# A change to a kernel

A Trainium2 kernel in Tile for eight cores. Each change is traced through the code before it is run; then its result is given, and at the end why.

## The inputs

From the reference program:

~~~python
D_MODEL = 1024
BATCH = 1
SEQ = 1024
DEPTH = 1
D_A = 1024
N_HEADS = 4
HEAD_DIM = D_A // N_HEADS
QK_CONV = 4
CHUNK = 64
D_B = 1024
DW_K = 31
EPS = 1e-6
SPLIT_SIZES = (D_A, D_A, D_A, D_A, N_HEADS, N_HEADS, D_A,
               2 * D_B, D_B,
               D_MODEL, D_MODEL)
N_PROJ = int(sum(SPLIT_SIZES))
SPLIT_POINTS = tuple(int(s) for s in np.cumsum(SPLIT_SIZES)[:-1])
kernel_name = "hybrid_mlstm_conformer_conv_gated_merge"
_first_inputs = setup_float32
_narrow_inputs = setup_float32
_drawn_inputs = setup_float32
def setup_float32(seed: int = 0) -> dict:
    key = jax.random.key(0)
    ks = jax.random.split(key, 16)
    L = DEPTH
    nrm = lambda k, shape, scale: jax.random.normal(k, shape, jnp.float32) * scale
    f_bias = jnp.tile(jnp.linspace(3.0, 6.0, N_HEADS, dtype=jnp.float32), (L, 1))
    b_if = jnp.concatenate([nrm(ks[3], (L, N_HEADS), 0.1),
                            f_bias + nrm(ks[4], (L, N_HEADS), 0.1)], axis=-1)
    return {
        "x": nrm(ks[0], (BATCH, SEQ, D_MODEL), 1.0),
        "norm_g": 1.0 + nrm(ks[1], (L, D_MODEL), 0.02),
        "w_in": nrm(ks[2], (L, D_MODEL, N_PROJ), D_MODEL ** -0.5),
        "b_if": b_if,
        "conv_qk_w": nrm(ks[5], (L, QK_CONV, 2 * D_A), QK_CONV ** -0.5),
        "conv_qk_b": nrm(ks[6], (L, 2 * D_A), 0.02),
        "mhn_g": 1.0 + nrm(ks[7], (L, D_A), 0.02),
        "dw_w": nrm(ks[8], (L, DW_K, D_B), DW_K ** -0.5),
        "dw_b": nrm(ks[9], (L, D_B), 0.02),
        "ln_g": 1.0 + nrm(ks[10], (L, D_B), 0.02),
        "ln_b": nrm(ks[11], (L, D_B), 0.02),
        "w_pa": nrm(ks[12], (L, D_A, D_MODEL), D_A ** -0.5),
        "w_pb": nrm(ks[13], (L, D_B, D_MODEL), D_B ** -0.5),
        "w_out": nrm(ks[14], (L, D_MODEL, D_MODEL), D_MODEL ** -0.5),
        "final_g": 1.0 + nrm(ks[15], (D_MODEL,), 0.02),
    }
def setup_float32(seed=0):
    import zlib
    import numpy as np
    out = dict(_first_inputs(seed))
    spreads = {}
    factors = {'norm_g': 5.851,
     'conv_qk_b': 200.0,
     'mhn_g': 140.405,
     'dw_b': 7.698,
     'ln_g': 133.176,
     'ln_b': 126.552,
     'final_g': 23.367}
    for name, (base, spread) in spreads.items():
        noise = np.random.default_rng([zlib.crc32(name.encode()), seed]).standard_normal(out[name].shape)
        drawn = base * np.exp(spread * noise) if base else spread * noise
        out[name] = __import__('jax').numpy.asarray(drawn.astype(out[name].dtype))
    for name, factor in factors.items():
        out[name] = (out[name] * factor).astype(out[name].dtype)
    return out
def setup_float32(seed=0):
    out = dict(_narrow_inputs(seed))
    wider = {'mhn_g': 4.65, 'ln_g': 4.65, 'ln_b': 4.67, 'final_g': 3.21}
    for name, times in wider.items():
        mean = out[name].mean()
        out[name] = (mean + times * (out[name] - mean)).astype(out[name].dtype)
    return out
def setup_float32(seed=0):
    import zlib
    import numpy as np
    out = dict(_drawn_inputs(seed))
    spreads = {}
    factors = {}
    for name, (base, spread) in spreads.items():
        noise = np.random.default_rng([zlib.crc32(name.encode()), seed]).standard_normal(out[name].shape)
        drawn = base * np.exp(spread * noise) if base else spread * noise
        out[name] = __import__('jax').numpy.asarray(drawn.astype(out[name].dtype))
    for name, factor in factors.items():
        out[name] = (out[name] * factor).astype(out[name].dtype)
    return out
def setup_inputs():
    return {k: jnp.asarray(v).astype(jnp.bfloat16) for k, v in setup_float32(0).items()}
~~~

## The kernel

This version passes the check below.

~~~python
import math
import concourse.bass as bass
from concourse import mybir
from concourse.libnrt import CoreAddress, get_dma_mask_from_physical, logical_to_physical_core_id
from concourse.masks import make_identity
BF = mybir.dt.bfloat16
F32 = mybir.dt.float32
ACT = mybir.ActivationFunctionType
OP = mybir.AluOpType
ENG = mybir.EngineType
RG = [list(range(8))]
D = 1024
EPS = 1e-6
PADU = 32
OFF = dict(q=0, k=1024, v=2048, o=3072, i=4096, f=4100, za=4104, a=5128, b=6152, zb=7176, ga=8200, gb=9224)
def input_shard_spec():
    return {}
def route(arm, rank):
    dst = arm.logical - arm.logical % 8 + rank
    src_phys = logical_to_physical_core_id(arm.logical, arm.node_id_4)
    dst_phys = logical_to_physical_core_id(dst, arm.node_id_4)
    peer = CoreAddress.from_physical(dst_phys)
    return peer.pnc, peer.rid, get_dma_mask_from_physical(src_phys, dst_phys)
def senders(arm, rank):
    src = arm.logical - arm.logical % 8 + rank
    src_phys = logical_to_physical_core_id(src, arm.node_id_4)
    return bin(get_dma_mask_from_physical(src_phys, logical_to_physical_core_id(arm.logical, arm.node_id_4))).count("1")
def kernel(tc, ins, outs):
    nc = tc.nc
    pid = nc.sync.partition_id()
    gpid = nc.gpsimd.partition_id()
    head = gpid // 2
    x = ins["x"][0]
    w_in = ins["w_in"][0].rearrange("(k p) n -> p k n", p=128)
    out = outs[0][0]
    def col(off, n=128):
        return bass.ds(pid * 128 + off, n)
    def gcol(off, n=128):
        return bass.ds(gpid * 128 + off, n)
    with (
        tc.sbuf_pool(name="cst", bufs=1) as cst,
        tc.sbuf_pool(name="wk", bufs=1) as wk,
        tc.sbuf_pool(name="rot", bufs=2) as rot,
        tc.sbuf_pool(name="bigp", bufs=4) as bigp,
        tc.sbuf_pool(name="wp", bufs=8) as wp,
        tc.sbuf_pool(name="f4p", bufs=4) as f4p,
        tc.sbuf_pool(name="t2p", bufs=6) as t2p,
        tc.psum_pool(name="ps", bufs=8) as psp,
        tc.tile_pool(name="drp", bufs=1, space=bass.MemoryType.DRAM) as drp,
        tc.manual_schedule(),
    ):
        def psum(shape=(128, 512), dt=F32):
            return psp.tile(list(shape), dt, name="ps", tag="ps")
        def after(first, second):
            tc.add_manual_dep(
                second.ins, first.ins.name, mybir.DependencyInfo(mybir.DependencyClass.Sync, mybir.DependencyReason.DATA), reason="order"
            )
        def big(name):
            return bigp.tile([128, 8, D], BF, name=name, tag="big")
        def f4k(name, shape=(128, D)):
            return f4p.tile(list(shape), F32, name=name, tag="f4k")
        def t2(name, shape=(128, D)):
            return t2p.tile(list(shape), BF, name=name, tag="t2")
        ident_f = cst.tile([128, 128], F32, name="ident_f")
        make_identity(nc, ident_f[:])
        ident = cst.tile([128, 128], BF, name="ident")
        nc.vector.tensor_copy(out=ident[:], in_=ident_f[:])
        epst = cst.tile([128, 1], F32, name="epst")
        nc.gpsimd.memset(epst[:], EPS)
        warm = cst.tile([128, 1], F32, name="warm")
        nc.scalar.activation(out=warm[:], in_=epst[:], func=ACT.Sqrt)
        rows8 = lambda t: t[0].rearrange("(k p) -> k p", p=128)
        vrow = wk.tile([8, 128], BF, name="vrow")
        xall = big("xall")
        xt = [xall[:, i, :] for i in range(8)]
        hT = wk.tile([128, 8, D], BF, name="hT")
        W = {}
        def loadx(i):
            nc.sync.dma_start(out=xt[i], in_=x[i * 128 : (i + 1) * 128, :])
        def loadw(n):
            W[n] = wp.tile([128, 8, 128], BF, name=f"w_{n}", tag="w")
            nc.sync.dma_start(out=W[n][:], in_=w_in[:, :, col(OFF[n])])
        def loadbig(n, src):
            t = big(n)
            nc.sync.dma_start(out=t[:], in_=src)
            return t
        loadx(0)
        nc.sync.dma_start(out=vrow[:], in_=rows8(ins["norm_g"]))
        loadx(1)
        wv = wk.tile([128, 8, 130], BF, name="wv")
        wif = w_in[:, :, OFF["i"] : OFF["i"] + 8].rearrange("p k (a n) -> p k a n", n=4)
        for a in range(2):
            nc.gpsimd.dma_start(out=wv[:, :, 128 + a : 129 + a], in_=wif[:, :, a, bass.ds(head, 1)])
        nc.sync.dma_start(out=wv[:, :, 0:128], in_=w_in[:, :, col(OFF["v"])])
        loadx(2)
        loadx(3)
        vrow2 = wk.tile([32, 128], BF, name="vrow2")
        vrow3 = wk.tile([32, 128], BF, name="vrow3")
        for a in range(2):
            nc.sync.dma_start(out=vrow2[2 + 4 * a : 6 + 4 * a, :], in_=ins["conv_qk_w"][0][:, col(1024 * a)])
        nc.sync.dma_start(out=vrow2[0:2, :], in_=ins["conv_qk_b"][0].rearrange("(a n) -> a n", a=2)[:, col(0)])
        loadx(4)
        loadw("q")
        loadx(5)
        loadx(6)
        loadx(7)
        loadw("k")
        bif_b = wk.tile([128, 2], BF, name="bif_b")
        for a in range(2):
            nc.gpsimd.dma_start(out=bif_b[:, a : a + 1], in_=ins["b_if"][:, bass.ds(head + 4 * a, 1)].partition_broadcast(128))
        nc.gpsimd.dma_start(out=vrow3[0:1, :], in_=ins["mhn_g"][:, gcol(0)])
        nc.gpsimd.dma_start(out=vrow3[1:2, :], in_=ins["dw_b"][:, gcol(0)])
        nc.gpsimd.dma_start(out=vrow3[2:10, :], in_=rows8(ins["ln_g"]))
        nc.gpsimd.dma_start(out=vrow3[10:18, :], in_=rows8(ins["ln_b"]))
        dwr = wk.tile([128, 128], BF, name="dwr")
        nc.gpsimd.memset(dwr[:], 0.0)
        for i in range(4):
            m0 = 1 if i == 3 else 0
            t0 = 2 - i + 4 * m0
            nc.gpsimd.dma_start(
                out=dwr[32 * i + m0 : 32 * i + 8, :], in_=ins["dw_w"][0][t0 : 31 - i : 4, gcol(0)]
            )
        for n in ("b", "a", "zb", "o", "za"):
            loadw(n)
        km = "(k p) n -> p k n"
        v1 = wk.tile([128, 8, 129], BF, name="v1")
        nc.gpsimd.memset(v1[:, :, 128:129], 1.0)
        pre = {}
        for n in ("q", "k"):
            pre[n] = t2(f"pre_{n}", (128, 4 + D))
            nc.gpsimd.memset(pre[n][:, 0:4], 0.0)
        ones_f = cst.tile([128, 128], F32, name="ones_f")
        nc.gpsimd.memset(ones_f[:], 1.0)
        tri = cst.tile([128, 128], F32, name="tri")
        nc.gpsimd.affine_select(out=tri[:], in_=ones_f[:], compare_op=OP.is_ge, fill=0.0, base=0, pattern=[[1, 128]], channel_multiplier=-1)
        orow = wk.tile([1, 9], F32, name="orow")
        nc.gpsimd.memset(orow[:], 0.0)
        nsel = cst.tile([8, 8, 128], F32, name="nsel")
        nc.gpsimd.memset(nsel[:], -1.0)
        nc.gpsimd.affine_select(out=nsel[:], in_=nsel[:], compare_op=OP.is_equal, fill=0.0, base=0, pattern=[[-1, 8], [0, 128]], channel_multiplier=1)
        mask = cst.tile([128, 128], F32, name="mask")
        nc.gpsimd.memset(mask[:], 0.0)
        nc.gpsimd.affine_select(out=mask[:], in_=mask[:], compare_op=OP.is_ge, fill=-1e30, base=0, pattern=[[1, 128]], channel_multiplier=-1)
        onesd = cst.tile([128, 128], BF, name="onesd")
        nc.gpsimd.memset(onesd[:], 1.0 / D)
        nhalf = cst.tile([128, 8], F32, name="nhalf")
        nc.gpsimd.memset(nhalf[:], -0.5)
        U4 = wk.tile([128, 4, PADU + D], BF, name="U4")
        nc.gpsimd.memset(U4[:, :, 0 : PADU + 4], 0.0)
        xown = wk.tile([128, D], BF, name="xown")
        fg = wk.tile([128, D], BF, name="fg")
        def rsqrt(o, a, scale, eps, n=1):
            nc.gpsimd.tensor_scalar(out=o, in0=a, scalar1=scale, scalar2=eps, op0=OP.mult, op1=OP.add)
            nc.gpsimd.tensor_tensor(out=o, in0=o, in1=nhalf[:, 0:n], op=OP.pow)
        ss = wk.tile([128, 8], F32, name="ss")
        rstd = wk.tile([128, 8], F32, name="rstd")
        ifT = wk.tile([128, 2, 8], F32, name="ifT")
        xns = {}
        vps_ = {}
        g8 = cst.tile([128, 8], F32, name="g8")
        def norm(i):
            junk = rot.tile([128, D], BF, name="junk")
            c = slice(i, i + 1)
            nc.scalar.activation(out=junk[:], in_=xt[i], func=ACT.Square, accum_out=ss[:, c])
            nc.scalar.activation(out=rstd[:, c], in_=ss[:, c], func=ACT.Sqrt, scale=1.0 / D, bias=epst[:])
            nc.vector.reciprocal(out=rstd[:, c], in_=rstd[:, c])
            xns[i] = rot.tile([128, D], BF, name="xn")
            nc.vector.tensor_scalar(out=xns[i][:], in0=xt[i], scalar1=rstd[:, c], scalar2=None, op0=OP.mult)
        def flip(i):
            pt = psum((128, 8, 128), BF)
            for k in range(8):
                nc.tensor.transpose(pt[:, k, :], xns[i][:, k * 128 : (k + 1) * 128], ident[:])
            c = slice(i * 128, (i + 1) * 128)
            nv = 7
            nc.vector.tensor_tensor(out=hT[:, 0:nv, c], in0=pt[:, 0:nv, :], in1=g8[:, 0:nv].unsqueeze(2).to_broadcast([128, nv, 128]), op=OP.mult)
            for k in range(nv, 8):
                nc.scalar.activation(out=hT[:, k, c], in_=pt[:, k, :], func=ACT.Copy, scale=g8[:, k : k + 1])
        def vproj(i):
            p = psum((128, 130))
            for k in range(8):
                nc.tensor.matmul(p[:], lhsT=hT[:, k, i * 128 : (i + 1) * 128], rhs=wv[:, k, :], start=(k == 0), stop=(k == 7))
            vps_[i] = p
        def vout(i):
            p = vps_[i]
            nc.scalar.activation(out=v1[:, i, 0:128], in_=p[:, 0:128], func=ACT.Copy)
            nc.vector.tensor_copy(out=ifT[:, :, i], in_=p[:, 128:130])
        def proj(n, h, p=None, k0=0, k1=8):
            if p is None:
                p = psum()
            for k in range(k0, k1):
                nc.tensor.matmul(p[:], lhsT=W[n][:, k, :], rhs=hT[:, k, h * 512 : (h + 1) * 512], start=(k == 0), stop=(k == 7))
            return p
        acc = {n: f4k(f"acc_{n}") for n in ("q", "k")}
        vec = cst.tile([128, 10], F32, name="vec")
        vec3 = cst.tile([128, 18], F32, name="vec3")
        qk = wk.tile([128, 2, D], BF, name="qk")
        qkr = wk.tile([128, 2, D], BF, name="qkr")
        QK = ("q", "k")
        def wc(j, t):
            return vec[:, 2 + 4 * j + t : 3 + 4 * j + t]
        def conv_in(n, h):
            j = QK.index(n)
            c = slice(h * 512, (h + 1) * 512)
            p = proj(n, h)
            nc.scalar.activation(out=pre[n][:, 4 + h * 512 : 4 + (h + 1) * 512], in_=p[:], func=ACT.Copy)
            nc.scalar.activation(out=acc[n][:, c], in_=p[:], func=ACT.Identity, scale=wc(j, 3), bias=vec[:, j : j + 1])
        def conv_tap(n, h, t):
            j = QK.index(n)
            c = slice(h * 512, (h + 1) * 512)
            nc.vector.scalar_tensor_tensor(out=acc[n][:, c], in0=pre[n][:, 1 + t + h * 512 : 1 + t + (h + 1) * 512], scalar=wc(j, t), in1=acc[n][:, c], op0=OP.mult, op1=OP.add)
        norm(0)
        gps = psum((128, 8), BF)
        nc.tensor.transpose(gps[:], vrow[:], ident[0:8, 0:8])
        nc.vector.tensor_copy(out=g8[:], in_=gps[:])
        norm(1)
        flip(0)
        norm(2)
        flip(1)
        vproj(0)
        norm(3)
        vout(0)
        flip(2)
        vproj(1)
        norm(4)
        vout(1)
        flip(3)
        vproj(2)
        norm(5)
        vout(2)
        flip(4)
        vproj(3)
        vps = psum((128, 10), BF)
        nc.tensor.transpose(vps[:], vrow2[0:10, :], ident[0:10, 0:10])
        nc.vector.tensor_copy(out=vec[:], in_=vps[:])
        norm(6)
        vout(3)
        flip(5)
        vproj(4)
        norm(7)
        vout(4)
        flip(6)
        conv_in("q", 0)
        flip(7)
        vproj(5)
        vout(5)
        conv_in("k", 0)
        vproj(6)
        vproj(7)
        vout(6)
        vout(7)
        hTown = wk.tile([128, 8, 128], BF, name="hTown")
        nc.sync.dma_start(out=hTown[:], in_=hT[:, :, bass.ds(pid * 128, 128)])
        w_ga = loadbig("w_ga", w_in[:, :, OFF["ga"] : OFF["ga"] + D])
        w_gb = big("w_gb")
        nc.sync.dma_start(out=w_gb[:, 0:3, :], in_=w_in[:, 0:3, OFF["gb"] : OFF["gb"] + D])
        bif = wk.tile([128, 2], F32, name="bif")
        gi = wk.tile([128, 8], F32, name="gi")
        gf = wk.tile([128, 8], F32, name="gf")
        gt = wk.tile([128, 8], F32, name="gt")
        lf = wk.tile([128, 8], F32, name="lf")
        cs = wk.tile([128, 8], F32, name="cs")
        nc.vector.tensor_copy(out=bif[:], in_=bif_b[:])
        nc.vector.tensor_scalar(out=gf[:], in0=ifT[:, 1, :], scalar1=bif[:, 1:2], scalar2=None, op0=OP.add)
        nc.vector.scalar_tensor_tensor(out=gt[:], in0=gf[:], scalar=-1.0, in1=gf[:], op0=OP.mult, op1=OP.max)
        nc.scalar.activation(out=gt[:], in_=gt[:], func=ACT.Exp, scale=-1.0)
        nc.scalar.activation(out=gt[:], in_=gt[:], func=ACT.Ln, bias=1.0)
        nc.vector.tensor_scalar(out=gi[:], in0=ifT[:, 0, :], scalar1=bif[:, 0:1], scalar2=None, op0=OP.add)
        for t in (2, 1, 0):
            conv_tap("q", 0, t)
        conv_in("q", 1)
        nc.vector.scalar_tensor_tensor(out=lf[:], in0=gf[:], scalar=0.0, in1=gt[:], op0=OP.min, op1=OP.subtract)
        nc.vector.tensor_tensor_scan(out=cs[:], data0=ones_f[:, 0:8], data1=lf[:], initial=0.0, op0=OP.mult, op1=OP.add)
        nc.vector.tensor_tensor(out=cs[:], in0=cs[:], in1=lf[:], op=OP.subtract)
        conv_in("k", 1)
        fps = psum((128, 8))
        nc.tensor.matmul(fps[:], lhsT=tri[:], rhs=lf[:], start=True, stop=False)
        nc.tensor.matmul(fps[:], lhsT=ones_f[:], rhs=cs[:], start=False, stop=True)
        for t in (2, 1, 0):
            conv_tap("q", 1, t)
        nc.scalar.activation(out=qk[:, 0, :], in_=acc["q"][:], func=ACT.Silu)
        Fc = wk.tile([128, 8], F32, name="Fc")
        nc.vector.tensor_copy(out=Fc[:], in_=fps[:])
        av = wk.tile([128, 8], F32, name="av")
        nc.vector.tensor_tensor(out=av[:], in0=gi[:], in1=Fc[:], op=OP.subtract)
        abias = wk.tile([128, 8], F32, name="abias")
        nc.vector.tensor_scalar(out=abias[:], in0=av[:], scalar1=-math.log(16.0), scalar2=None, op0=OP.add)
        u = t2("u")
        def unit_b(h):
            pb = proj("b", h)
            sb = rot.tile([128, 512], BF, name="sb", tag="half", bufs=3)
            nc.scalar.activation(out=sb[:], in_=pb[:], func=ACT.Tanh, scale=0.5)
            return sb
        def unit_u(h, sb, pa):
            nc.vector.scalar_tensor_tensor(out=u[:, h * 512 : (h + 1) * 512], in0=sb[:], scalar=1.0, in1=pa[:], op0=OP.add, op1=OP.mult)
        sb0 = unit_b(0)
        aps = psum((8, 128))
        nc.tensor.transpose(aps[:], av[:], ident_f[:])
        aT = wk.tile([8, 128], F32, name="aT")
        nc.vector.tensor_copy(out=aT[:], in_=aps[:])
        Mr = wk.tile([8, 128], F32, name="Mr")
        nc.vector.tensor_tensor_scan(out=Mr[:], data0=aT[:], data1=aT[:], initial=0.0, op0=OP.max, op1=OP.max)
        conv_tap("k", 0, 2)
        conv_tap("k", 0, 1)
        pa0 = proj("a", 0, None, 0, 4)
        tps = psum((1, 8))
        nc.tensor.transpose(tps[:], Mr[:, 127:128], ident_f[0:8, 0:8])
        trow = wk.tile([1, 8], F32, name="trow")
        nc.vector.tensor_copy(out=trow[:], in_=tps[:])
        nc.vector.tensor_tensor_scan(out=orow[:, 1:9], data0=trow[:], data1=trow[:], initial=0.0, op0=OP.max, op1=OP.max)
        conv_tap("k", 0, 0)
        conv_tap("k", 1, 2)
        proj("a", 0, pa0, 4, 8)
        ops_ = psum((8, 1))
        nc.tensor.transpose(ops_[:], orow[:, 0:8], ident_f[0:1, 0:1])
        ocol = wk.tile([8, 1], F32, name="ocol")
        nc.vector.tensor_copy(out=ocol[:], in_=ops_[:])
        Mx = wk.tile([8, 128], F32, name="Mx")
        nc.vector.tensor_scalar(out=Mx[:], in0=Mr[:], scalar1=ocol[:], scalar2=None, op0=OP.max)
        conv_tap("k", 1, 1)
        conv_tap("k", 1, 0)
        nc.scalar.activation(out=qk[:, 1, :], in_=acc["k"][:], func=ACT.Silu)
        with tc.collective(replica_groups=RG, shared_outs=[qkr[:]], sems=1, stream="pair") as cc:
            (recv,) = cc.sems
            for arm in tc.SwitchCoreId([ENG.Pool], n=128):
                pnc, rid, m = route(arm, (arm.logical % 8) ^ 1)
                cc.remote_dma(qkr[:], qk[:], remote_sem=recv, pid=pnc, routing_id=rid, dma_engine_mask=m)
                cc.wait_inc(recv, bin(m).count("1"), acquire=[qkr[:]])
        unit_u(0, sb0, pa0)
        ud = drp.tile([128, D], BF, name="ud")
        nc.sync.dma_start(out=ud[:, 0:512], in_=u[:, 0:512])
        sb1 = unit_b(1)
        mps = psum((128, 8))
        nc.tensor.transpose(mps[:], Mx[:], ident_f[0:8, 0:8])
        flo = wk.tile([128, 8], F32, name="flo")
        nc.vector.tensor_tensor(out=flo[:], in0=mps[:], in1=Fc[:], op=OP.add)
        negM = f4k("negM", (128, 8, 128))
        for h in range(2):
            p = psum()
            for b in range(4):
                nc.tensor.matmul(p[:, b * 128 : (b + 1) * 128], lhsT=nsel[:, 4 * h + b, :], rhs=Mx[:], start=True, stop=True)
            nc.vector.tensor_copy(out=negM[:, 4 * h : 4 * h + 4, :], in_=p[:].rearrange("p (b t) -> p b t", b=4))
        pa1 = proj("a", 1)
        unit_u(1, sb1, pa1)
        nc.sync.dma_start(out=ud[:, 512:], in_=u[:, 512:])
        for i in range(4):
            nc.sync.dma_start(out=U4[32 * i : 32 * i + 32, :, PADU + i :], in_=ud[:].rearrange("(j c) t -> c j t", j=4)[:, :, 0 : D - i])
        nc.sync.dma_start(out=w_gb[:, 3:8, :], in_=w_in[:, 3:8, OFF["gb"] : OFF["gb"] + D])
        w_pb = big("w_pb")
        pbk = ins["w_pb"][0].rearrange(km, p=128)
        nc.sync.dma_start(out=w_pb[:, 0:4, :], in_=pbk[:, 0:4, :])
        negMd = f4k("negMd", (128, 8, 128))
        nc.vector.tensor_tensor(out=negMd[:], in0=negM[:], in1=mask[:].unsqueeze(1).to_broadcast([128, 8, 128]), op=OP.add)
        nc.scalar.activation(out=flo[:], in_=flo[:], func=ACT.Exp, scale=-1.0)
        dec = [wk.tile([128, (8 - s) * 128], BF, name=f"dec{s}") for s in range(8)]
        for s in range(7):
            nc.scalar.activation(out=dec[s][:, 128:], in_=negM[:, s + 1 :, :].rearrange("p b t -> p (b t)"), func=ACT.Exp, bias=abias[:, s : s + 1])
        for s in range(8):
            nc.scalar.activation(out=dec[s][:, 0:128], in_=negMd[:, s, :], func=ACT.Exp, bias=abias[:, s : s + 1])
        A1 = wk.tile([128, 8, 256], BF, name="A1")
        for h in range(2):
            p = proj("zb", h)
            nc.scalar.activation(out=A1[:, 4 * h : 4 * h + 4, 128:256], in_=p[:].rearrange("p (b t) -> p b t", b=4), func=ACT.Silu)
        def scores(s, lo, hi):
            p = psum((128, hi - lo))
            nc.tensor.matmul(p[:], lhsT=qk[:, 1, s * 128 : (s + 1) * 128], rhs=qk[:, 0, lo:hi], start=True, stop=False)
            nc.tensor.matmul(p[:], lhsT=qkr[:, 1, s * 128 : (s + 1) * 128], rhs=qkr[:, 0, lo:hi], start=False, stop=True)
            o = s * 128
            nc.vector.tensor_tensor(out=dec[s][:, lo - o : hi - o], in0=p[:], in1=dec[s][:, lo - o : hi - o], op=OP.mult)
        A2 = wk.tile([128, 8, 130], BF, name="A2")
        ssq = wk.tile([128, 8], F32, name="ssq")
        nums = {}
        def values(b0, n):
            p = psum((128, n, 129))
            for b in range(b0, b0 + n):
                for s in range(b + 1):
                    nc.tensor.matmul(p[:, b - b0, :], lhsT=dec[s][:, (b - s) * 128 : (b - s + 1) * 128], rhs=v1[:, s, :], start=(s == 0), stop=(s == b))
            d = p[:, :, 128]
            den = rot.tile([128, 3], F32, name="den")
            nc.vector.tensor_tensor(out=den[:, 0:n], in0=d, in1=flo[:, b0 : b0 + n], op=OP.max)
            nc.vector.scalar_tensor_tensor(out=den[:, 0:n], in0=d, scalar=-1.0, in1=den[:, 0:n], op0=OP.mult, op1=OP.max)
            nc.vector.reciprocal(out=den[:, 0:n], in_=den[:, 0:n])
            hh = rot.tile([128, 3, 128], BF, name="hh")
            nc.vector.tensor_tensor(out=hh[:, 0:n, :], in0=p[:, :, 0:128], in1=den[:, 0:n].unsqueeze(2).to_broadcast([128, n, 128]), op=OP.mult)
            for b in range(b0, b0 + n):
                hj = rot.tile([128, 128], BF, name="hj")
                nc.scalar.activation(out=hj[:], in_=hh[:, b - b0, :], func=ACT.Square, accum_out=ssq[:, b : b + 1])
            nums[b0] = hh
        def emit(b0, n):
            hh = nums[b0]
            pt = psum((128, n, 128), BF)
            for b in range(n):
                nc.tensor.transpose(pt[:, b, :], hh[:, b, :], ident[:])
            nc.vector.scalar_tensor_tensor(out=A2[:, b0 : b0 + n, 0:128], in0=pt[:], scalar=mhg[:], in1=sz[:].rearrange("p (b t) -> p b t", b=8)[:, b0 : b0 + n, :], op0=OP.mult, op1=OP.mult)
        sz = wk.tile([128, D], BF, name="sz")
        vps3 = psum((128, 18), BF)
        nc.tensor.transpose(vps3[:], vrow3[0:18, :], ident[0:18, 0:18])
        nc.vector.tensor_copy(out=vec3[:], in_=vps3[:])
        mhg = cst.tile([128, 1], F32, name="mhg")
        nc.vector.tensor_scalar(out=mhg[:], in0=vec3[:, 0:1], scalar1=0.5, scalar2=None, op0=OP.mult)
        def gate_o(h):
            po = proj("o", h)
            so = rot.tile([128, 512], BF, name="so", tag="half", bufs=3)
            nc.scalar.activation(out=so[:], in_=po[:], func=ACT.Tanh, scale=0.5)
            return so
        def gate_z(h, so):
            pz = proj("za", h)
            za = rot.tile([128, 512], BF, name="za", tag="half", bufs=3)
            nc.scalar.activation(out=za[:], in_=pz[:], func=ACT.Silu)
            nc.vector.scalar_tensor_tensor(out=sz[:, h * 512 : (h + 1) * 512], in0=so[:], scalar=1.0, in1=za[:], op0=OP.add, op1=OP.mult)
        dwT = wk.tile([128, 128], BF, name="dwT")
        dwh = wk.tile([128, 4, 8], F32, name="dwh")
        DW = t2("DW", (128, 32, 32))
        eye32 = cst.tile([128, 32], BF, name="eye32")
        nc.vector.transpose(out=dwT[:], in_=dwr[:])
        for i in range(4):
            nc.vector.tensor_copy(out=eye32[32 * i : 32 * i + 32, :], in_=ident_f[32 * i : 32 * i + 32, 32 * i : 32 * i + 32])
        nc.vector.tensor_scalar(out=dwh[:], in0=dwT[:].rearrange("p (j m) -> p j m", j=4)[:, :, 0:8], scalar1=0.5, scalar2=None, op0=OP.mult)
        nc.vector.tensor_tensor(
            out=DW[:],
            in0=eye32[:].unsqueeze(1).to_broadcast([128, 32, 32]),
            in1=dwh[:].rearrange("p j m -> p (j m)").unsqueeze(2).to_broadcast([128, 32, 32]),
            op=OP.mult,
        )
        def dwconv(h):
            p = psum()
            for m in range(8):
                sh = PADU + h * 512 - 4 * (7 - m)
                for j in range(4):
                    nc.tensor.matmul(p[32 * j : 32 * j + 32, :], lhsT=DW[:, j * 8 + m, :], rhs=U4[:, j, sh : sh + 512], start=(m == 0), stop=(m == 7), tile_position=(0, 32 * j))
            return nc.scalar.activation(out=A1[:, 4 * h : 4 * h + 4, 0:128], in_=p[:].rearrange("p (b t) -> p b t", b=4), func=ACT.Identity, bias=vec3[:, 1:2])
        so0 = gate_o(0)
        gate_z(0, so0)
        for s in range(4):
            scores(s, s * 128, 512)
        dwconv(0)
        for s in range(4):
            scores(s, 512, D)
        a1_done = dwconv(1)
        R1 = wk.tile([128, 8, 256], BF, name="R1")
        with tc.collective(replica_groups=RG, shared_outs=[R1[:]], sems=1) as cc:
            (recv,) = cc.sems
            inc = cc.remote_dma_broadcast_einops(R1[:], A1[:], remote_sem=recv, rearrange="R P S F -> S P R F")
            cc.wait_inc(recv, inc, acquire=[R1[:]])
        after(a1_done, nc.sync.dma_start(out=w_pb[:, 4:8, :], in_=pbk[:, 4:8, :]))
        w_pa = loadbig("w_pa", ins["w_pa"][0].rearrange(km, p=128))
        values(0, 3)
        for s in range(4, 8):
            scores(s, s * 128, D)
        so1 = gate_o(1)
        emit(0, 3)
        values(3, 3)
        gate_z(1, so1)
        mu = psum((128, 128))
        for k in range(8):
            nc.tensor.matmul(mu[:], lhsT=onesd[:], rhs=R1[:, k, 0:128], start=(k == 0), stop=(k == 7))
        bc8 = lambda ap: ap.unsqueeze(1).to_broadcast([128, 8, 128])
        values(6, 2)
        emit(3, 3)
        uc = f4k("uc", (128, 8, 128))
        nc.vector.tensor_tensor(out=uc[:], in0=R1[:, :, 0:128], in1=bc8(mu[:]), op=OP.subtract)
        usq = rot.tile([128, 8, 128], BF, name="usq", tag="junk")
        nc.scalar.activation(out=usq[:], in_=uc[:], func=ACT.Square)
        def own(w, rhs, h):
            p = psum((128, 4, 128))
            for j in range(4):
                for k in range(8):
                    nc.tensor.matmul(p[:, j, :], lhsT=w[:, k, (4 * h + j) * 128 : (4 * h + j + 1) * 128], rhs=rhs[:, k, :], start=(k == 0), stop=(k == 7))
            return p
        s4 = lambda h: slice(4 * h, 4 * h + 4)
        tga = wk.tile([128, 8, 128], BF, name="tga")
        tgb = wk.tile([128, 8, 128], BF, name="tgb")
        pga = own(w_ga, hTown, 0)
        emit(6, 2)
        nc.vector.tensor_copy(out=A2[:, :, 128], in_=ssq[:])
        a2_done = nc.vector.tensor_tensor(out=A2[:, :, 129], in0=ssq[:], in1=A2[:, :, 128], op=OP.subtract)
        R2 = wk.tile([128, 8, 130], BF, name="R2")
        with tc.collective(replica_groups=RG, shared_outs=[R2[:]], sems=1) as cc:
            (recv,) = cc.sems
            inc = cc.remote_dma_broadcast_einops(R2[:], A2[:], remote_sem=recv, rearrange="R P S F -> S P R F")
            cc.wait_inc(recv, inc, acquire=[R2[:]])
        w_out = []
        for k in range(8):
            w = wp.tile([128, D], BF, name=f"w_out{k}", tag="w")
            after(a2_done, nc.sync.dma_start(out=w[:], in_=ins["w_out"][0][k * 128 : (k + 1) * 128, :]))
            w_out.append(w)
        nc.sync.dma_start(out=xown[:], in_=x[bass.ds(pid * 128, 128), :])
        nc.sync.dma_start(out=fg[:], in_=ins["final_g"].rearrange("(o n) -> o n", o=1).partition_broadcast(128))
        nc.scalar.activation(out=tga[:, s4(0), :], in_=pga[:], func=ACT.Tanh, scale=0.5)
        var = psum((128, 128))
        for k in range(8):
            nc.tensor.matmul(var[:], lhsT=onesd[:], rhs=usq[:, k, :], start=(k == 0), stop=(k == 7))
        urs = wk.tile([128, 128], F32, name="urs")
        nc.scalar.activation(out=urs[:], in_=var[:], func=ACT.Sqrt, bias=epst[:])
        nc.vector.reciprocal(out=urs[:], in_=urs[:])
        nc.vector.tensor_tensor(out=uc[:], in0=uc[:], in1=bc8(urs[:]), op=OP.mult)
        pga = own(w_ga, hTown, 1)
        ub = t2("ub", (128, 8, 128))
        for k in range(8):
            nc.scalar.activation(out=ub[:, k, :], in_=uc[:, k, :], func=ACT.Silu, scale=vec3[:, 2 + k : 3 + k], bias=vec3[:, 10 + k : 11 + k])
        nc.scalar.activation(out=tga[:, s4(1), :], in_=pga[:], func=ACT.Tanh, scale=0.5)
        pgb = [own(w_gb, hTown, h) for h in range(2)]
        s8 = wk.tile([128, 4, 2], F32, name="s8")
        nc.vector.tensor_tensor(out=s8[:].rearrange("p h two -> p (h two)"), in0=R2[:, :, 128], in1=R2[:, :, 129], op=OP.add)
        hs = wk.tile([128, 4], F32, name="hs")
        nc.vector.tensor_tensor(out=hs[:], in0=s8[:, :, 0], in1=s8[:, :, 1], op=OP.add)
        rsqrt(hs[:], hs[:], 1.0 / 256, EPS, 4)
        nc.vector.tensor_tensor(out=ub[:], in0=ub[:], in1=R1[:, :, 128:256], op=OP.mult)
        dg = wk.tile([128, 4, 128], F32, name="dg")
        nc.vector.tensor_tensor(out=dg[:], in0=ident_f[:].unsqueeze(1).to_broadcast([128, 4, 128]), in1=hs[:].unsqueeze(2).to_broadcast([128, 4, 128]), op=OP.mult)
        for h in range(2):
            nc.scalar.activation(out=tgb[:, s4(h), :], in_=pgb[h][:], func=ACT.Tanh, scale=0.5)
        pb0 = own(w_pb, ub, 0)
        rb = psum((128, 4, 128))
        nc.tensor.matmul(rb[:], lhsT=ones_f[:], rhs=dg[:], start=True, stop=True)
        oa = t2("oa", (128, 8, 128))
        nc.vector.tensor_tensor(
            out=oa[:].rearrange("p (h two) t -> p h two t", two=2),
            in0=R2[:, :, 0:128].rearrange("p (h two) t -> p h two t", two=2),
            in1=rb[:].unsqueeze(2).to_broadcast([128, 4, 2, 128]),
            op=OP.mult,
        )
        mb = t2("mb", (128, 8, 128))
        nc.vector.scalar_tensor_tensor(out=mb[:, s4(0), :], in0=tgb[:, s4(0), :], scalar=1.0, in1=pb0[:], op0=OP.add, op1=OP.mult)
        nc.vector.scalar_tensor_tensor(out=mb[:, s4(1), :], in0=tgb[:, s4(1), :], scalar=1.0, in1=own(w_pb, ub, 1)[:], op0=OP.add, op1=OP.mult)
        mT = t2("mT", (128, 8, 128))
        for h in range(2):
            mt = rot.tile([128, 4, 128], F32, name="mt")
            nc.vector.scalar_tensor_tensor(out=mt[:], in0=tga[:, s4(h), :], scalar=1.0, in1=own(w_pa, oa, h)[:], op0=OP.add, op1=OP.mult)
            nc.vector.tensor_tensor(out=mT[:, s4(h), :], in0=mt[:], in1=mb[:, s4(h), :], op=OP.add)
        nc.scalar.activation(out=warm[:], in_=epst[:], func=ACT.Sqrt)
        zz = f4k("zz")
        zf = f4k("zf")
        zss = wk.tile([128, 2], F32, name="zss")
        pz = [psum(), psum()]
        for kh in range(2):
            for h in range(2):
                for k in range(4 * kh, 4 * kh + 4):
                    nc.tensor.matmul(pz[h][:], lhsT=mT[:, k, :], rhs=w_out[k][:, h * 512 : (h + 1) * 512], start=(k == 0), stop=(k == 7))
        for h in range(2):
            c = slice(h * 512, (h + 1) * 512)
            nc.vector.scalar_tensor_tensor(out=zz[:, c], in0=pz[h][:], scalar=0.5, in1=xown[:, c], op0=OP.mult, op1=OP.add)
            zj = rot.tile([128, 512], BF, name="zj", tag="half", bufs=3)
            nc.scalar.activation(out=zj[:], in_=zz[:, c], func=ACT.Square, accum_out=zss[:, h : h + 1])
        nc.vector.tensor_tensor(out=zf[:, 0:512], in0=zz[:, 0:512], in1=fg[:, 0:512], op=OP.mult)
        zr = wk.tile([128, 1], F32, name="zr")
        nc.vector.tensor_tensor(out=zr[:], in0=zss[:, 0:1], in1=zss[:, 1:2], op=OP.add)
        nc.scalar.activation(out=zr[:], in_=zr[:], func=ACT.Sqrt, scale=1.0 / D, bias=epst[:])
        nc.vector.reciprocal(out=zr[:], in_=zr[:])
        y = rot.tile([128, D], BF, name="y", tag="xn")
        nc.scalar.activation(out=y[:, 0:512], in_=zf[:, 0:512], func=ACT.Copy, scale=zr[:])
        nc.vector.scalar_tensor_tensor(out=y[:, 512:], in0=zz[:, 512:], scalar=zr[:], in1=fg[:, 512:], op0=OP.mult, op1=OP.mult)
        Y = big("Y")
        with tc.collective(replica_groups=RG, shared_outs=[Y[:]], sems=7, stream="gather") as cc:
            recv = cc.sems
            for arm in tc.SwitchCoreId([ENG.Pool], n=128):
                r = arm.logical % 8
                if r:
                    pnc, rid, m = route(arm, 0)
                    cc.remote_dma(Y[:, r, :], y[:], remote_sem=recv[r - 1], pid=pnc, routing_id=rid, dma_engine_mask=m)
                else:
                    cc.wait_entry_barrier(synchronizes=[Y[:]])
                    for q in range(1, 8):
                        cc.wait_inc(recv[q - 1], senders(arm, q), acquire=[Y[:, q, :]])
        with tc.If(pid == 0):
            nc.sync.dma_start(out=out[0:128, :], in_=y[:])
            for i in range(1, 8):
                nc.sync.dma_start(out=out[i * 128 : (i + 1) * 128, :], in_=Y[:, i, :])
~~~

## The check

Each version is built for the chip and then run in the instruction-level simulator with its race detector on. The run must end, and the outputs must be finite and agree with the reference within bounds. A version can fail by a data race, a semaphore race, a deadlock, NaN or inf, wrong values, a read of memory that it has not written, or a refusal by the build. The simulator fills memory that was never written with NaN and refuses most reads of bytes that still belong to an earlier tile. Tile gives a tile its slot at its first write; tiles of one tag take their slots in the order in which the code first writes them, while other ready work may be reordered; a deadlock over slots is found when the kernel is built. The race detector takes semaphore waits and drains, with what follows from them, as order. Queue order serves between TensorE's matmuls and transposes, except in the row-tile case below; on another engine it does not order a compute instruction's write after an earlier compute instruction's read, whatever the distance. It also counts as data races, when nothing orders them, two engines on one PSUM bank and 32-partition quadrant, reads included; two matmuls from different row tiles of one tiling mode into one bank and quadrant; and two Pool instructions in which different Q7 cores both read or both write the same 16 partitions, the cores being counted from each operand's start partition. A wait on an engine's compute instruction covers its earlier compute instructions. Most reads of SBUF or PSUM bytes last written under another tensor's name are refused, padding included.

## Change 1, to the kernel above

~~~diff
--- before.py
+++ after.py
@@ -159,12 +159,12 @@
         vps_ = {}
         g8 = cst.tile([128, 8], F32, name="g8")
         def norm(i):
-            junk = rot.tile([128, D], BF, name="junk")
+            junk = rot.tile([128, D], BF, name="junk", bufs=1)
             c = slice(i, i + 1)
             nc.scalar.activation(out=junk[:], in_=xt[i], func=ACT.Square, accum_out=ss[:, c])
             nc.scalar.activation(out=rstd[:, c], in_=ss[:, c], func=ACT.Sqrt, scale=1.0 / D, bias=epst[:])
             nc.vector.reciprocal(out=rstd[:, c], in_=rstd[:, c])
-            xns[i] = rot.tile([128, D], BF, name="xn")
+            xns[i] = rot.tile([128, D], BF, name="xn", bufs=4)
             nc.vector.tensor_scalar(out=xns[i][:], in0=xt[i], scalar1=rstd[:, c], scalar2=None, op0=OP.mult)
         def flip(i):
             pt = psum((128, 8, 128), BF)
@@ -209,44 +209,28 @@
             c = slice(h * 512, (h + 1) * 512)
             nc.vector.scalar_tensor_tensor(out=acc[n][:, c], in0=pre[n][:, 1 + t + h * 512 : 1 + t + (h + 1) * 512], scalar=wc(j, t), in1=acc[n][:, c], op0=OP.mult, op1=OP.add)
         norm(0)
+        norm(1)
         gps = psum((128, 8), BF)
         nc.tensor.transpose(gps[:], vrow[:], ident[0:8, 0:8])
         nc.vector.tensor_copy(out=g8[:], in_=gps[:])
-        norm(1)
-        flip(0)
         norm(2)
-        flip(1)
-        vproj(0)
-        norm(3)
-        vout(0)
-        flip(2)
-        vproj(1)
-        norm(4)
-        vout(1)
-        flip(3)
-        vproj(2)
-        norm(5)
-        vout(2)
-        flip(4)
-        vproj(3)
-        vps = psum((128, 10), BF)
-        nc.tensor.transpose(vps[:], vrow2[0:10, :], ident[0:10, 0:10])
-        nc.vector.tensor_copy(out=vec[:], in_=vps[:])
-        norm(6)
-        vout(3)
-        flip(5)
-        vproj(4)
-        norm(7)
-        vout(4)
-        flip(6)
-        conv_in("q", 0)
-        flip(7)
-        vproj(5)
-        vout(5)
-        conv_in("k", 0)
-        vproj(6)
+        for i in range(8):
+            flip(i)
+            if i + 3 < 8:
+                norm(i + 3)
+            if i:
+                vproj(i - 1)
+            if i > 1:
+                vout(i - 2)
+            if i == 4:
+                vps = psum((128, 10), BF)
+                nc.tensor.transpose(vps[:], vrow2[0:10, :], ident[0:10, 0:10])
+                nc.vector.tensor_copy(out=vec[:], in_=vps[:])
+            if i == 5:
+                conv_in("q", 0)
         vproj(7)
         vout(6)
+        conv_in("k", 0)
         vout(7)
         hTown = wk.tile([128, 8, 128], BF, name="hTown")
         nc.sync.dma_start(out=hTown[:], in_=hT[:, :, bass.ds(pid * 128, 128)])
@@ -430,11 +414,7 @@
             return nc.scalar.activation(out=A1[:, 4 * h : 4 * h + 4, 0:128], in_=p[:].rearrange("p (b t) -> p b t", b=4), func=ACT.Identity, bias=vec3[:, 1:2])
         so0 = gate_o(0)
         gate_z(0, so0)
-        for s in range(4):
-            scores(s, s * 128, 512)
         dwconv(0)
-        for s in range(4):
-            scores(s, 512, D)
         a1_done = dwconv(1)
         R1 = wk.tile([128, 8, 256], BF, name="R1")
         with tc.collective(replica_groups=RG, shared_outs=[R1[:]], sems=1) as cc:
@@ -443,23 +423,32 @@
             cc.wait_inc(recv, inc, acquire=[R1[:]])
         after(a1_done, nc.sync.dma_start(out=w_pb[:, 4:8, :], in_=pbk[:, 4:8, :]))
         w_pa = loadbig("w_pa", ins["w_pa"][0].rearrange(km, p=128))
+        for s in range(4):
+            scores(s, s * 128, 512)
+        for s in range(4):
+            scores(s, 512, D)
         values(0, 3)
         for s in range(4, 8):
             scores(s, s * 128, D)
         so1 = gate_o(1)
         emit(0, 3)
-        values(3, 3)
-        gate_z(1, so1)
         mu = psum((128, 128))
         for k in range(8):
             nc.tensor.matmul(mu[:], lhsT=onesd[:], rhs=R1[:, k, 0:128], start=(k == 0), stop=(k == 7))
         bc8 = lambda ap: ap.unsqueeze(1).to_broadcast([128, 8, 128])
+        uc = f4k("uc", (128, 8, 128))
+        nc.vector.tensor_tensor(out=uc[:], in0=R1[:, :, 0:128], in1=bc8(mu[:]), op=OP.subtract)
+        usq = rot.tile([128, 8, 128], BF, name="usq", tag="junk", bufs=1)
+        nc.scalar.activation(out=usq[:], in_=uc[:], func=ACT.Square)
+        values(3, 3)
+        gate_z(1, so1)
+        var = psum((128, 128))
+        for k in range(8):
+            nc.tensor.matmul(var[:], lhsT=onesd[:], rhs=usq[:, k, :], start=(k == 0), stop=(k == 7))
+        urs = wk.tile([128, 128], F32, name="urs")
         values(6, 2)
         emit(3, 3)
-        uc = f4k("uc", (128, 8, 128))
-        nc.vector.tensor_tensor(out=uc[:], in0=R1[:, :, 0:128], in1=bc8(mu[:]), op=OP.subtract)
-        usq = rot.tile([128, 8, 128], BF, name="usq", tag="junk")
-        nc.scalar.activation(out=usq[:], in_=uc[:], func=ACT.Square)
+        nc.scalar.activation(out=urs[:], in_=var[:], func=ACT.Sqrt, bias=epst[:])
         def own(w, rhs, h):
             p = psum((128, 4, 128))
             for j in range(4):
@@ -486,11 +475,6 @@
         nc.sync.dma_start(out=xown[:], in_=x[bass.ds(pid * 128, 128), :])
         nc.sync.dma_start(out=fg[:], in_=ins["final_g"].rearrange("(o n) -> o n", o=1).partition_broadcast(128))
         nc.scalar.activation(out=tga[:, s4(0), :], in_=pga[:], func=ACT.Tanh, scale=0.5)
-        var = psum((128, 128))
-        for k in range(8):
-            nc.tensor.matmul(var[:], lhsT=onesd[:], rhs=usq[:, k, :], start=(k == 0), stop=(k == 7))
-        urs = wk.tile([128, 128], F32, name="urs")
-        nc.scalar.activation(out=urs[:], in_=var[:], func=ACT.Sqrt, bias=epst[:])
         nc.vector.reciprocal(out=urs[:], in_=urs[:])
         nc.vector.tensor_tensor(out=uc[:], in0=uc[:], in1=bc8(urs[:]), op=OP.mult)
         pga = own(w_ga, hTown, 1)
@@ -546,7 +530,7 @@
         nc.vector.tensor_tensor(out=zr[:], in0=zss[:, 0:1], in1=zss[:, 1:2], op=OP.add)
         nc.scalar.activation(out=zr[:], in_=zr[:], func=ACT.Sqrt, scale=1.0 / D, bias=epst[:])
         nc.vector.reciprocal(out=zr[:], in_=zr[:])
-        y = rot.tile([128, D], BF, name="y", tag="xn")
+        y = rot.tile([128, D], BF, name="y", tag="xn", bufs=4)
         nc.scalar.activation(out=y[:, 0:512], in_=zf[:, 0:512], func=ACT.Copy, scale=zr[:])
         nc.vector.scalar_tensor_tensor(out=y[:, 512:], in0=zz[:, 512:], scalar=zr[:], in1=fg[:, 512:], op0=OP.mult, op1=OP.mult)
         Y = big("Y")
~~~

### Trace

1. The hunks, in order.
   - `norm`: tag `junk` goes from 2 buffers to `bufs=1`, and tag `xn` from 2 to `bufs=4`.
   - Prologue: norms run further ahead of flips in a loop, `conv_in("q", 0)` moves to i == 5, and `conv_in("k", 0)` goes after `vproj(7)`. These use PSUM tag `ps`.
   - `scores(0..3)` move from around `dwconv` to after the R1 collective; they touch `dec` and `ps`.
   - `mu`, `uc` and `usq` move ahead of `values(3,3)`, and `usq` gets `bufs=1`. `var` and `urs` move ahead of `values(6,2)`, and the Sqrt follows `emit(3,3)`.
   - The old `var`/`urs` block is removed.
   - `y` gets `bufs=4` under tag `xn`.

2. Tag consistency. `junk` is used by `norm` and `usq`, both now with `bufs=1`. `xn` is used by `norm` and `y`, both with `bufs=4`. Every tile of both tags is 1024 bf16 values, or 2048 B per partition. The counts agree.

3. Slots of `xn`. norm(0), norm(1) and norm(2) take slots 0, 1 and 2. At i=0, flip(0) reads slot 0, then norm(3) takes slot 3. At i=1, flip(1) is followed by norm(4), which needs slot 0; its reader flip(0) comes earlier in the code. At i=4, flip(4) is followed by norm(7) in slot 3, read by flip(3). From i=5 on, `i + 3 < 8` is false. `y` reuses slot 0, last read by flip(4). There is no cycle.

4. Single `junk` slot. Only ACT writes it during the norms and nothing reads it. `usq` takes the slot after norm(7), and its readers are the `var` matmuls. No later tile has this tag, so no wait can be circular.

5. First reads in the prologue. `g8` is written from `gps` before flip(0) reads it. `vec` is written at i == 4, and conv_in("q", 0) first reads it at i == 5. proj("q", 0) reads hT columns 0:512, written by flips 0 to 3. conv_in("k", 0) comes after that. vout(i-2) reads `vps_[i-2]`, made one trip earlier; vout(6) and vout(7) follow vproj(6) and vproj(7). Each value has a writer ahead of it.

6. PSUM slots in the prologue. On a middle trip, i=5, the live tiles are pt(5), vproj(4), vproj(3) until vout(3), and the q projection. That is four of eight banks. At the tail, vproj(6), vproj(7), pt(7) and the k projection are also four. Each is drained by ACT or DVE work that needs no later PSUM tile, so eight slots suffice.

7. Moved `scores`. Does any reader of `dec[0..3]` now come too early? values(0,3) reads dec[0], dec[1] and dec[2] for blocks 0 to 2, and both scores loops stand above it. `dwconv` reads only U4 and DW. The R1 exchange sends A1, which the scores do not touch. The order holds.

8. Moved LayerNorm work. `mu` reads R1 after `acquire=[R1[:]]`. `uc` reads `mu`, `usq` reads `uc`, and `var` reads `usq`; each is written above its read. `uc` is the fifth f4k tile over four slots and takes the slot of `acc_q`, whose last reader is the Silu into `qk`. `urs` is written by the Sqrt after `emit(3,3)`, and the reciprocal follows. `var` holds one bank through values(6,2) and emit(3,3), which need two more at a time. Every core sends A1 before waiting on R1, so holding values(3,3) behind `mu` makes no cycle.

9. Operands. No engine changes for any moved instruction. `uc` has R1 in SBUF and `mu` in PSUM, one PSUM input on VectorE. ACT reads `var` from PSUM. These are legal.

10. Space. `junk` loses 2048 B and `xn` gains 4096 B, a net +2048 B per partition. Does it still fit? The sum below is padded to 32 B.
    - cst: ident_f, ones_f, tri and mask 2048; nsel 4096; ident and onesd 512; the small tiles 384. Total 7040.
    - wk, large: hT 16384, U4 8448, dec 9216, A1+R1+qk+qkr 16384, xown+fg+hTown+sz+tga+tgb+dg 14336, wv+v1+A2+R2 8320. Subtotal 73088.
    - wk, rest: vrow, vrow2, vrow3, dwr and dwT 1280; aT, Mr, Mx and urs 2048; dwh 128; the small ones 768. Total wk 77312.
    - bigp 65536, wp 16384, f4p 16384.
    - t2p: `pre` is 2056 B, padded to 2080, times 6: 12480.
    - rot after the change: junk 2048, xn 8192, half 3072, den 64, hh 1536, hj 512, mt 4096. Total 19520.

11. The total is 7040 + 77312 + 65536 + 16384 + 16384 + 12480 + 19520 = 214656 B. The Trainium skill's SBUF page gives 224 KiB active less 16 KiB of descriptor scratch, about 208 KiB or 212992 B. The change is over by 1664 B. The passing version came to 212608 B, 384 B under the limit, so the same sum agrees with its pass.

12. Could padding explain the excess? Dropping all 32 B rounding saves about 508 B and leaves 214148 B, still over. Could a pool share bytes between tags? `cst`, `wk`, `rot` and the others open together in one `with` and stay open to the end, and each tag keeps its own slots. The allocator's exact ceiling is not printed and the page's figure is approximate; that is the remaining doubt.

13. Weighing. The reordering shows no race, unwritten read or slot cycle; its riskiest access is `usq` in the single `junk` slot, closed by the absence of any later tile of that tag. The space excess is met first, at the build, on every schedule. The forecast is that the build refuses the kernel for lack of SBUF.

Verdict before the run: the build refuses it (chance of passing: 27 in 100).

### Result

The version was refused by the build.

~~~text
ValueError: Not enough space for pool "t2p" with 12.1875 kb per partition, max_allocated=0 in MemoryType.SB. There was 10.40625 kb per partition left
Pool allocated at kernel.py:62
~~~

## Trying a fix

Steps 10 and 11 found it: `xn` at `bufs=4` gives `rot` a net 2048 B. The message has `t2p` needing 12.1875 KiB (12480 B) with 10.40625 KiB (10656 B) left, 1824 B short. Three `xn` slots, also in `y`, free 2048 B.

~~~diff
--- before.py
+++ after.py
@@ -165,5 +165,5 @@
             nc.scalar.activation(out=rstd[:, c], in_=ss[:, c], func=ACT.Sqrt, scale=1.0 / D, bias=epst[:])
             nc.vector.reciprocal(out=rstd[:, c], in_=rstd[:, c])
-            xns[i] = rot.tile([128, D], BF, name="xn", bufs=4)
+            xns[i] = rot.tile([128, D], BF, name="xn", bufs=3)
             nc.vector.tensor_scalar(out=xns[i][:], in0=xt[i], scalar1=rstd[:, c], scalar2=None, op0=OP.mult)
         def flip(i):
@@ -531,5 +531,5 @@
         nc.scalar.activation(out=zr[:], in_=zr[:], func=ACT.Sqrt, scale=1.0 / D, bias=epst[:])
         nc.vector.reciprocal(out=zr[:], in_=zr[:])
-        y = rot.tile([128, D], BF, name="y", tag="xn", bufs=4)
+        y = rot.tile([128, D], BF, name="y", tag="xn", bufs=3)
         nc.scalar.activation(out=y[:, 0:512], in_=zf[:, 0:512], func=ACT.Copy, scale=zr[:])
         nc.vector.scalar_tensor_tensor(out=y[:, 512:], in0=zz[:, 512:], scalar=zr[:], in1=fg[:, 512:], op0=OP.mult, op1=OP.mult)
~~~

One `junk` and three `xn` buffers equal the passing version's two and two, so `t2p` finds 12704 B for its 12480 B. `norm(i + 3)` stands below `flip(i)`, the last reader of the slot it takes, so three slots keep the run-ahead without a cycle. PSUM peaks stay below eight, and `var` is drained by the Sqrt. A fault in the reordered part that the build refusal hid is the remaining risk, and a small one. Chance of passing: 90 in 100.

The patched version passed the check.

The run confirms that the two `bufs=3` edits make the pools fit and that the reordered part passes the check; the patched version was not run on a chip. The patch cures the shortage. It gives up the fourth `xn` slot, so the write of `norm(i + 3)` goes to the slot that `flip(i)` reads. Untested, `bufs=5` in `t2p` would free 2080 B; its eight tiles reuse slots whose readers stand earlier.

## Why change 1 failed

Each tag's slots, at its largest padded tile, count in full for as long as the pool is open, and all SBUF pools here are open together. The rule comes from the code's `with` and the build's message; the Trainium skill's SBUF page gives only about 208 KiB usable. Before the change, two `junk` and two `xn` slots left 224 B to spare.

On a chip. The build refuses this version, so no program exists and nothing reaches a chip.

The trace in hindsight. The forecast was right. Steps 10 and 11 decided it; the byte counts of the pools recount as printed, 202176 B before `t2p` and 12480 B for it.

Two figures in step 11 are off by 160 B: "over by 1664 B" is 1824 B by the message, and "384 B under the limit" is 224 B. The build's ceiling by this sum is 212832 B, not 212992 B. The printed lines do not show what holds the 160 B.

The result settles step 12's doubt about the ceiling, as far as this sum shows it. The space left over agrees with a sum in which no tags share bytes, and `t2p` is counted in slots rounded to 32 B.

Step 7 says that `dwconv` reads only U4 and DW; its activation also reads `bias=vec3[:, 1:2]`, which the moved scores do not touch either, so that step's conclusion holds. The reordering in steps 3 to 8 could not be run on the refused version. The patched version keeps that order, with three `xn` slots in place of the four that step 3 traces, and passed the check.

To carry over. When a change raises `bufs`, adds a tag or enlarges a tag's largest tile in a kernel this close to the SBUF limit, even where it lowers another tag, add up every pool in padded bytes, with each tag at its largest tile, and treat the roughly 208 KiB of the Trainium skill as a ceiling that may be some hundred bytes lower.
